# A change to a kernel

A Trainium2 kernel in Tile. Each change is traced through the code before it is run; then its result is given, and at the end why.

## The inputs

From the reference program:

~~~python
D_MODEL = 1024
BATCH = 1
SEQ = 512
DEPTH = 2
CHUNK = 64
Q_BLOCK = 128
N_HEADS = 4
HEAD_DIM = 128
BRANCH_W = N_HEADS * HEAD_DIM
RET_DK = HEAD_DIM
RET_DV = HEAD_DIM
GLA_DK = HEAD_DIM // 2
GLA_DV = HEAD_DIM
GLA_LOWRANK = 16
GLA_TAU = 16.0
FOX_D = HEAD_DIM
N_BRANCH = 3
D_FF = 2816
CONV_W = 3
ROPE_BASE = 10000.0
EPS = 1e-6
IN_SPLITS = (
    N_HEADS * RET_DK, N_HEADS * RET_DK, N_HEADS * RET_DV, N_HEADS * RET_DV,
    N_HEADS * GLA_DK, N_HEADS * GLA_DK, N_HEADS * GLA_DV, GLA_LOWRANK, N_HEADS * GLA_DV,
    N_HEADS * FOX_D, N_HEADS * FOX_D, N_HEADS * FOX_D, N_HEADS,
)
IN_W = sum(IN_SPLITS)
kernel_name = 'hybrid_ret_gla_fox_adaln_convffn'
F32 = jnp.float32
_drawn_inputs = setup_inputs
def setup_inputs(seed: int = 0) -> dict:
    key = jax.random.key(seed)
    ks = jax.random.split(key, 24)
    def nrm(k, shape, scale):
        return jax.random.normal(k, shape, F32) * scale
    L, D = DEPTH, D_MODEL
    return {
        'x': nrm(ks[0], (BATCH, SEQ, D), 1.0),
        'c': nrm(ks[1], (BATCH, D), 1.0),
        'norm1_g': 1.0 + nrm(ks[2], (L, D), 0.02),
        'norm2_g': 1.0 + nrm(ks[3], (L, D), 0.02),
        'w_ada': nrm(ks[4], (L, D, 6 * D), 0.5 * D ** -0.5),
        'b_ada': nrm(ks[5], (L, 6 * D), 0.02),
        'w_in': nrm(ks[6], (L, D, IN_W), D ** -0.5),
        'w_gla_a2': nrm(ks[7], (L, GLA_LOWRANK, N_HEADS * GLA_DK), GLA_LOWRANK ** -0.5),
        'b_gla_a': nrm(ks[8], (L, N_HEADS * GLA_DK), 0.1),
        'b_fox_f': 1.0 + nrm(ks[9], (L, N_HEADS), 0.1),
        'ret_norm_g': 1.0 + nrm(ks[10], (L, N_HEADS * RET_DV), 0.02),
        'gla_norm_g': 1.0 + nrm(ks[11], (L, GLA_DV), 0.02),
        'q_norm_g': 1.0 + nrm(ks[12], (L, FOX_D), 0.02),
        'k_norm_g': 1.0 + nrm(ks[13], (L, FOX_D), 0.02),
        'w_br': nrm(ks[14], (L, N_BRANCH, BRANCH_W, D), BRANCH_W ** -0.5),
        'w_mg': nrm(ks[15], (L, D, N_BRANCH * D), D ** -0.5),
        'b_mg': nrm(ks[16], (L, N_BRANCH * D), 0.02),
        'w_o': nrm(ks[17], (L, D, D), D ** -0.5),
        'w_up': nrm(ks[18], (L, D, 2 * D_FF), D ** -0.5),
        'w_conv': nrm(ks[19], (L, CONV_W, D_FF), CONV_W ** -0.5),
        'b_conv': nrm(ks[20], (L, D_FF), 0.02),
        'w_down': nrm(ks[21], (L, D_FF, D), D_FF ** -0.5),
    }
def setup_inputs(seed=0):
    import zlib
    import numpy as np
    out = dict(_drawn_inputs(seed))
    spreads = {}
    factors = {'norm1_g': 5.813,
     'norm2_g': 6.748,
     'b_gla_a': 7.698,
     'b_fox_f': 8.0,
     'ret_norm_g': 8.0,
     'gla_norm_g': 8.0,
     'q_norm_g': 8.0,
     'k_norm_g': 8.0,
     'b_mg': 8.0,
     'b_conv': 8.0}
    for name, (base, spread) in spreads.items():
        noise = np.random.default_rng([zlib.crc32(name.encode()), seed]).standard_normal(out[name].shape)
        drawn = base * np.exp(spread * noise) if base else spread * noise
        out[name] = jnp.asarray(drawn.astype(out[name].dtype))
    for name, factor in factors.items():
        out[name] = (out[name] * factor).astype(out[name].dtype)
    return out
~~~

## The kernel

This version passes the check below. Parts that the changes do not touch are left out, as marked.

~~~python
from contextlib import ExitStack
import concourse.bass as bass
import concourse.tile as tile
from concourse import mybir
from concourse._compat import with_exitstack
F32 = mybir.dt.float32
F32R = mybir.dt.float32r
BF16 = mybir.dt.bfloat16
AF = mybir.ActivationFunctionType
ALU = mybir.AluOpType
AX = mybir.AxisListType
E_ = ("e", 0)
P0 = ("p", 0)
P1 = ("p", 1)
P2 = ("p", 2)
L = 2
GB0 = 8
D = 1024
S = 512
NH = 4
HD = 128
DFF = 2816
KD = D // 128
KFF = DFF // 128
NB = S // 128
EPS = 1e-6
GKW = 276
UW = 1024
PC = {}
_o = 0
for _n, _w in (("g1", 8), ("g2", 8), ("bada", 48), ("bmg", 24), ("cw0", 22), ("cw1", 22), ("cw2", 22),
               ("cb", 22), ("retg", 4), ("glag", 1), ("qg", 1), ("kg", 1), ("foxb", 1)):
    PC[_n] = (_o, _w)
    _o += _w
NP = _o
CC = {}
_o = 0
for _n, _w in (("ident", 128), ("suf", 128), ("mask", 128), ("ind", 2),
               ("eps", 1), ("heps", 1), ("one", 1), ("mhalf", 1)):
    CC[_n] = (_o, _w)
    _o += _w
NC = _o
@with_exitstack
def tile_hybrid_layers(ctx: ExitStack, tc: tile.TileContext, xT, cvec, wall, wada, par, a2, cst, tabs, out):
    nc = tc.nc
    PS = bass.MemoryType.PSUM
    const = ctx.enter_context(tc.tile_pool(name="const", bufs=1))
    slots = ctx.enter_context(tc.tile_pool(name="slots", bufs=NSLOT))
    wr_p = ctx.enter_context(tc.tile_pool(name="wr", bufs=4))
    wh_p = ctx.enter_context(tc.tile_pool(name="wh", bufs=4))
    wl_p = ctx.enter_context(tc.tile_pool(name="wl", bufs=4))
    sm_p = ctx.enter_context(tc.tile_pool(name="sm", bufs=2))
    psm = ctx.enter_context(tc.tile_pool(name="psm", bufs=4, space=PS))
    psa = ctx.enter_context(tc.tile_pool(name="psa", bufs=4, space=PS))
    V, A, G, T, Q = nc.vector, nc.scalar, nc.gpsimd, nc.tensor, nc.sync
    def slot(nm, dt=F32):
        return slots.tile([128, S], dt, tag="slot", name=nm)
    def bm(nm="bm"):
        return psm.tile([128, S], F32, tag="m", name=nm)
    live = [0]
    def free(n=1):
        live[0] -= n
    def ba(nm="ba"):
        live[0] += 1
        return psa.tile([128, S], F32, tag="a", name=nm)
    C = const.tile([128, NC], F32, tag="cst", name="cst")
    def cc(n):
        o, w = CC[n]
        return C[:, o:o + w]
    P_l = [const.tile([128, NP], F32, tag=f"par{l}", name=f"par{l}") for l in range(L)]
    def pp(l, n, i=0, w=1):
        o, _ = PC[n]
        return P_l[l][:, o + i:o + i + w]
    mod = [const.tile([128, 48], F32, tag=f"mod{l}", name=f"mod{l}") for l in range(L)]
    der = [const.tile([128, 32], F32, tag=f"der{l}", name=f"der{l}") for l in range(L)]
    a2t = [const.tile([21, 256], F32, tag=f"a2{l}", name=f"a2{l}") for l in range(L)]
    cact = const.tile([128, D], F32, tag="cact", name="cact")
    crow = const.tile([1, D], F32, tag="crow", name="crow")
    ones = const.tile([128, 128], F32, tag="ones", name="ones")
    warm = const.tile([128, S], BF16, tag="warm", name="warm")
    x = [const.tile([128, S], F32, tag=f"x{k}", name=f"x{k}") for k in range(KD)]
    state = {"prep": 0, "dma": 0}
    raw, wgt = {}, {}
    NU = wall.shape[0]
    def dma_to(u):
        while state["dma"] < min(u, NU):
            i = state["dma"]
            raw[i] = wr_p.tile([128, UW], F32, tag="wr", name="wr")
            Q.dma_start(out=raw[i], in_=wall[i])
            state["dma"] += 1
    def prep_to(u):
        while state["prep"] < min(u, NU):
            i = state["prep"]
            dma_to(i + 1)
            hi = wh_p.tile([128, UW], F32R, tag="wh", name="wh")
            lo = wl_p.tile([128, UW], F32R, tag="wl", name="wl")
            r = raw.pop(i)
            A.copy(hi, r)
            V.tensor_tensor(lo, r, hi.bitcast(F32), op=ALU.subtract)
            wgt[i] = (hi, lo)
            state["prep"] += 1
    ada0 = {}
    ada_jobs = []
    ada_raw = []
    def ada_dma():
        if ada_jobs and not ada_raw:
            l, b, post = ada_jobs.pop(0)
            r = wr_p.tile([128, D], F32, tag="wr", name="ar")
            Q.dma_start(out=r, in_=wada[l * 48 + b])
            ada_raw.append((l, b, post, r))
    def ada_sum(l, b, r):
        V.scalar_tensor_tensor(out=r, in0=r, scalar=1.0, in1=cact, op0=ALU.mult, op1=ALU.mult,
                               accum_out=mod[l][:, b:b + 1])
    def ada_step():
        if ada_raw:
            l, b, post, r = ada_raw.pop(0)
            ada_sum(l, b, r)
            if post:
                post()
        ada_dma()
    def ada_need(l, sec):
        while any(j[:2] <= (l, sec * 8 + 7) for j in ada_raw + ada_jobs):
            ada_step()
    def ada_fin(l, sec, k0, k1):
        m = mod[l][:, sec * 8 + k0:sec * 8 + k1]
        b = pp(l, "bada", sec * 8 + k0, k1 - k0)
        if sec in (1, 4):
            V.scalar_tensor_tensor(out=m, in0=m, scalar=1.0, in1=b, op0=ALU.add, op1=ALU.add)
            V.tensor_tensor(m, m, pp(l, "g1" if sec == 1 else "g2", k0, k1 - k0), op=ALU.mult)
        else:
            V.tensor_tensor(m, m, b, op=ALU.add)
    for l in range(L):
        for sec in ((0, 1, 2, 3, 4, 5) if l else (2, 3, 4, 5)):
            for b in range(8):
                ada_jobs.append((l, sec * 8 + b, (lambda l=l, sec=sec: ada_fin(l, sec, 0, 8)) if b == 7 else None))
    def setup_layer(l):
        Q.dma_start(out=P_l[l], in_=par[l])
        Q.dma_start(out=a2t[l], in_=a2[l])
    def derive(l):
        d = der[l]
        V.tensor_scalar(d[:, 0:24], pp(l, "bmg", 0, 24), 0.5, None, op0=ALU.mult)
        V.tensor_scalar(d[:, 24:28], pp(l, "retg", 0, 4), 0.5, None, op0=ALU.mult)
        V.tensor_scalar(d[:, 28:29], pp(l, "glag"), 0.5, None, op0=ALU.mult)
        V.tensor_scalar(d[:, 29:30], pp(l, "qg"), float(HD) ** -0.5, None, op0=ALU.mult)
    pend = []
    active = []
    queue = []
    def flush():
        while pend:
            pend.pop(0)()
    def advance(kind):
        for g in list(active):
            t = g[1]
            if g[2] or t[0] != kind:
                continue
            if kind == "p" and live[0] + t[1] > 4:
                return
            if len(t) > 2 and not all(t[2]()):
                return
            g[2] = True
            g[1] = next(g[0], None)
            if g[1] is None:
                active.remove(g)
    def tick(n=1, fl=True):
        if fl:
            flush()
        for g in active:
            g[2] = False
        for _ in range(n):
            if queue and len(active) < 8 and tickcount[0] % rate[0] == 0:
                it = queue.pop(0)
                active.append([it, next(it), False])
        advance("e")
        advance("p")
        if ada_on[0] and tickcount[0] % 3 == 2:
            ada_step()
        tickcount[0] += 1
    tickcount = [0]
    rate = [1]
    ada_on = [True]
    def drain():
        flush()
        while active or queue:
            tick(1)
    def mm3(o, wh, wl, ah, al, first, last):
        T.matmul(o, lhsT=wh, rhs=ah, start=first, stop=False)
        T.matmul(o, lhsT=wh, rhs=al, start=False, stop=False)
        T.matmul(o, lhsT=wl, rhs=ah, start=False, stop=last)
    LA = 3
    cur = [0]
    hfree = {}
    def unit():
        u = cur[0]
        prep_to(u + 1)
        dma_to(u + LA)
        cur[0] += 1
        return wgt.pop(u)
    def ahead():
        prep_to(cur[0] + 2)
        dma_to(cur[0] + LA + 1)
    def col_block(act, evac, half=True, ticks=1):
        ahead()
        wh, wl = unit()
        o = bm()
        for kc in range(KD):
            sl = slice(kc * 128, kc * 128 + 128)
            mm3(o, wh[:, sl], wl[:, sl], act[kc][0], act[kc][1], kc == 0, kc == KD - 1)
            if kc == 3:
                tick(ticks)
        pend.append(lambda: evac(o))
        tick(ticks, False)
    HS = (slice(0, S // 2), slice(S // 2, S))
    FULL = slice(0, S)
    def square_acc(k, acc, ts=FULL):
        if k == 0:
            A.activation(acc[:, ts], x[k][:, ts], AF.Square)
        else:
            t = slot("sq")
            A.activation(t[:, ts], x[k][:, ts], AF.Square)
            V.tensor_tensor(acc[:, ts], acc[:, ts], t[:, ts], op=ALU.add)
    class Norm:
        def __init__(self, acc):
            self.acc = acc
            self.ps = bm("nrm")
            self.pb = bm("nrmb")
            self.rb = slot("rb")
            self.v = sm_p.tile([128, 4], F32, tag="v", name="v")
            self.r = sm_p.tile([128, 4], F32, tag="r", name="r")
        def sums(self, b0, b1):
            for b in range(b0, b1):
                T.matmul(self.ps[:, b:b + 1], lhsT=self.acc[:, b * 128:b * 128 + 128], rhs=ones[:, 0:1],
                         start=True, stop=True)
            v, r = self.v[:, b0:b1], self.r[:, b0:b1]
            V.tensor_scalar(v, self.ps[:, b0:b1], 1.0 / D, EPS, op0=ALU.mult, op1=ALU.add)
            G.tensor_tensor(r, v, cc("mhalf").to_broadcast([128, b1 - b0]), op=ALU.pow)
        def spread(self, b0, b1):
            for b in range(b0, b1):
                T.matmul(self.pb[:, b * 128:b * 128 + 128], lhsT=self.r[:, b:b + 1].to_broadcast([128, 128]),
                         rhs=cc("ident"), start=True, stop=True)
            ts = slice(b0 * 128, b1 * 128)
            A.copy(self.rb[:, ts], self.pb[:, ts])
    def h_alloc():
        return [(slot("hhi", F32R), slot("hlo", F32R)) for _ in range(KD)]
    def h_chunk(l, sec, k, rb, h, ts):
        Acol = mod[l][:, (sec + 1) * 8 + k:(sec + 1) * 8 + k + 1]
        Bcol = mod[l][:, sec * 8 + k:sec * 8 + k + 1]
        t = slot("ht")
        hi, lo = h[k][0][:, ts], h[k][1][:, ts]
        V.scalar_tensor_tensor(out=t[:, ts], in0=x[k][:, ts], scalar=Acol, in1=rb[:, ts], op0=ALU.mult, op1=ALU.mult)
        A.activation(hi, t[:, ts], AF.Identity, bias=Bcol)
        V.scalar_tensor_tensor(out=lo, in0=t[:, ts], scalar=Bcol, in1=hi.bitcast(F32), op0=ALU.add, op1=ALU.subtract)
    def head_group(l, sec, nm, h, half):
        live[0] += 4
        GB = GB0 if not half else 6
        banks = [bm() for _ in range(GB - 4)] + [psa.tile([128, S], F32, tag="a", name="ga") for _ in range(4)]
        got = {}
        def mms(kc, hf):
            ts = FULL if hf is None else HS[hf]
            for b in range(GB):
                f = kc * GB + b
                if f // 8 not in got:
                    ahead()
                    got[f // 8] = unit()
                wh, wl = got[f // 8]
                sl = slice((f % 8) * 128, (f % 8) * 128 + 128)
                o = banks[b][:, ts]
                st = kc == 0 and hf != 1
                sp = kc == KD - 1
                kw = {} if hf is None else {"skip_group_check": True}
                T.matmul(o, lhsT=wh[:, sl], rhs=h[kc][0][:, ts], start=st, stop=False, **kw)
                T.matmul(o, lhsT=wh[:, sl], rhs=h[kc][1][:, ts], start=False, stop=False, **kw)
                T.matmul(o, lhsT=wl[:, sl], rhs=h[kc][0][:, ts], start=False, stop=sp, **kw)
        if not half:
            prep_to(2)
            for kc in range(KD):
                sh, sc = (mod[0][:, i * 8 + kc:i * 8 + kc + 1] for i in (0, 1))
                for i, m in enumerate((sh, sc)):
                    part = sm_p.tile([128, 2], F32, tag="part", name="part")
                    for q in range(2):
                        r = ada0[kc, i, q]
                        V.scalar_tensor_tensor(out=r, in0=r, scalar=1.0, in1=cact[:, q * S:q * S + S], op0=ALU.mult,
                                               op1=ALU.mult, accum_out=part[:, q:q + 1])
                    V.scalar_tensor_tensor(out=m, in0=part[:, 0:1], scalar=1.0, in1=part[:, 1:2], op0=ALU.mult,
                                           op1=ALU.add)
                    ada_fin(0, i, kc, kc + 1)
                h_chunk(l, sec, kc, nm.rb, h, FULL)
                mms(kc, None)
        else:
            hc = lambda kc, hf: h_chunk(l, sec, kc, nm.rb, h, HS[hf])
            hc(1, 0)
            mms(0, 0)
            nm.sums(2, 4)
            hc(2, 0)
            mms(1, 0)
            nm.spread(2, 4)
            hc(0, 1)
            hc(3, 0)
            mms(2, 0)
            for kc in range(KD):
                if kc + 1 < KD:
                    hc(kc + 1, 1)
                mms(kc, 1)
                if kc + 3 < KD:
                    if kc + 4 < KD:
                        hc(kc + 4, 0)
                    mms(kc + 3, 0)
        return banks
    def tail_blocks(js, n, wof, act, upd, sq, acc, nxt):
        flush()
        os = {j: bm() for j in js}
        todo = {0: [], 1: []}
        for hf in (0, 1):
            for j in js:
                for kc in range(n):
                    def f(hf=hf, j=j, kc=kc):
                        wh, wl = wof(j, kc)
                        mm3(os[j][:, HS[hf]], wh, wl, act[kc][0][:, HS[hf]], act[kc][1][:, HS[hf]], kc == 0, kc == n - 1)
                        if kc == n - 1:
                            upd(j, os[j], HS[hf])
                            sq(j, acc, HS[hf])
                    todo[hf].append(f)
        for f in todo[0]:
            f()
        t = todo[1]
        for f in t[:7]:
            f()
        nm = Norm(acc)
        nm.sums(0, 2)
        for f in t[7:12]:
            f()
        nm.spread(0, 2)
        nxt(nm)
        for f in t[12:]:
            f()
        return nm
    def split(src, nm, scale=None):
        hi = slot(nm + "h", F32R)
        lo = slot(nm + "l", F32R)
        if scale is None:
            A.copy(hi, src)
            V.tensor_tensor(lo, src, hi.bitcast(F32), op=ALU.subtract)
        else:
            A.activation(hi, src, AF.Copy, scale=scale)
            V.scalar_tensor_tensor(out=lo, in0=src, scalar=scale, in1=hi.bitcast(F32), op0=ALU.mult, op1=ALU.subtract)
        return hi, lo
    def layer(l, nm, h):
        R = {}
        def qk_norm(i):
            raw_t = R["qk", i]
            sq = slot("qsq")
            yield E_
            A.activation(sq, raw_t, AF.Square)
            yield P1
            ps = ba("qn")
            T.matmul(ps, lhsT=ones, rhs=sq, start=True, stop=True)
            yield E_
            y, t, v = slot("qy"), sq, slot("qv")
            A.activation(y, ps, AF.Ln, bias=cc("eps"), scale=1.0 / HD)
            A.activation(v, ps, AF.Identity, bias=cc("heps"), scale=-0.5 / HD)
            A.activation(y, y, AF.Exp, scale=-0.5)
            V.tensor_tensor(t, y, y, op=ALU.mult)
            V.tensor_tensor(t, t, v, op=ALU.mult)
            free()
            V.scalar_tensor_tensor(out=y, in0=t, scalar=1.5, in1=y, op0=ALU.add, op1=ALU.mult)
            g = der[l][:, 29:30] if i < 4 else pp(l, "kg")
            V.scalar_tensor_tensor(out=raw_t, in0=raw_t, scalar=g, in1=y, op0=ALU.mult, op1=ALU.mult)
            R["qn", i] = True
        A.preload_act_table_set("natural_log_exp_and_others")
        banks = head_group(l, 0, nm, h, l > 0)
        if l == 0:
            setup_layer(1)
            derive(1)
        def qk_evac(i):
            def f(o):
                R["qk", i] = slot("qk")
                if i % 2:
                    A.copy(R["qk", i], o)
                else:
                    V.tensor_copy(R["qk", i], o)
                queue.append(qk_norm(i))
            return f
        ahead()
        for i, o in enumerate(banks):
            qk_evac(i)(o)
        free(4)
        def tok_group(nunits, kper, width, evac):
            flush()
            os = [bm() for _ in range(NB)]
            k = 0
            for _ in range(nunits):
                ahead()
                wh, wl = unit()
                for kk in range(min(kper, KD - k)):
                    ws = slice(kk * width, kk * width + width)
                    for b in range(NB):
                        bs = slice(b * 128, b * 128 + 128)
                        o = os[b][:, 0:width]
                        T.matmul(o, lhsT=h[k][0][:, bs], rhs=wh[:, ws], start=k == 0, stop=False)
                        T.matmul(o, lhsT=h[k][0][:, bs], rhs=wl[:, ws], start=False, stop=False)
                        T.matmul(o, lhsT=h[k][1][:, bs], rhs=wh[:, ws], start=False, stop=k == KD - 1)
                    k += 1
                    if kk == 0:
                        tick()
                tick(1, False)
            for b in range(NB):
                pend.append(lambda b=b: evac(b, os[b]))
        def v_evac(nm):
            def f(b, o):
                R[nm, b] = slot(nm)
                if b % 2:
                    A.copy(R[nm, b], o)
                else:
                    V.tensor_copy(R[nm, b], o)
            return f
        def gk_evac(b, o):
            if b == 0:
                R["gk"] = [slot("gk"), slot("gk")]
                R["sml"] = sm_p.tile([128, NB, 20], F32, tag="sml", name="sml")
            A.copy(R["gk"][b // 2][:, (b % 2) * 256:(b % 2) * 256 + 256], o[:, 0:256])
            V.tensor_copy(R["sml"][:, b, :], o[:, 256:276])
            if b == NB - 1:
                queue.append(gates_item())
                queue.append(la_item(0))
                queue.append(la_item(1))
                for hh in range(NH):
                    for ib in range(NB):
                        queue.append(fox_item(hh, ib))
        def gates_item():
            yield P1
# ... lines 430 to 436 left out
            V.tensor_copy(gl[0:20, :], ps[0:20, :])
            free()
            e = slot("fe")
            m = slot("fm")
            fb = pp(l, "foxb")[0:4]
            A.activation(e[0:4], gl[0:4], AF.Abs, bias=fb)
            A.activation(e[0:4], e[0:4], AF.Exp, scale=-1.0)
            A.activation(e[0:4], e[0:4], AF.Ln, bias=cc("one")[0:4])
            V.tensor_scalar(m[0:4], gl[0:4], fb, 0.0, op0=ALU.add, op1=ALU.min)
            yield E_
            V.tensor_tensor(m[0:4], m[0:4], e[0:4], op=ALU.subtract)
            V.memset(e[0:4], 1.0)
            cum = slot("cum")
            V.tensor_tensor_scan(cum[0:4], e[0:4], m[0:4], 0.0, op0=ALU.mult, op1=ALU.add)
            yield P1
            pc = ba("cumc")
            for b in range(NB):
                T.transpose(pc[:, b * 4:b * 4 + 4], in_=cum[0:4, b * 128:b * 128 + 128],
                            identity=cc("ident")[0:4, 0:4])
            cb = [slot("cumb") for _ in range(NH)]
            for hh in range(NH):
                Q.dma_start(out=cb[hh], in_=cum[hh:hh + 1, None, :].to_broadcast([1, 128, S]))
            yield E_
            R["cumc"] = sm_p.tile([128, 16], F32, tag="cumc", name="cumc")
            V.tensor_copy(R["cumc"], pc[:, 0:16])
            free()
            R["cumb"] = cb
        R["la"] = [None, None]
        R["kd"] = [None, None]
        R["an"] = [None, None]
        def la_item(bp):
            yield ("p", 1, lambda: ["glrT" in R])
            ps = ba("la")
            for j in range(2):
                b = 2 * bp + j
                T.matmul(ps[:, j * 256:j * 256 + 256], lhsT=R["glrT"][0:21, b * 128:b * 128 + 128], rhs=a2t[l],
                         start=True, stop=True)
            yield E_
            e, la = slot("lae"), slot("la")
            A.activation(e, ps, AF.Abs)
            A.activation(e, e, AF.Exp, scale=-1.0)
            A.activation(e, e, AF.Ln, bias=cc("one"))
            V.tensor_scalar(la, ps, 0.0, None, op0=ALU.min)
            free()
            yield E_
            V.tensor_tensor(la, la, e, op=ALU.subtract)
            yield P2
            pS, pa = ba("laS"), ba("lan")
# ... lines 485 to 494 left out
            an = sm_p.tile([128, 8], F32, tag=f"an{bp}", name="an")
# ... lines 496 to 501 left out
        def fox_item(hh, ib):
# ... lines 503 to 509 left out
            st = sm_p.tile([128, 3], F32, tag="fst", bufs=6, name="fst")
# ... lines 511 to 539 left out
        def rot_evac(nm, i):
            def f(o):
                r = slot(nm)
                t = slot("rt")
                V.tensor_tensor(t[0:64], o[64:128], R["sin"][0:64], op=ALU.mult)
                V.tensor_tensor(t[64:128], o[0:64], R["sin"][64:128], op=ALU.mult)
                V.tensor_tensor(r, o, R["cos"], op=ALU.mult)
                V.tensor_tensor(r, r, t, op=ALU.add)
                R[nm, i] = r
            return f
        def gate_evac(nm, i):
            def f(o):
                g = slot(nm)
                A.activation(g, o, AF.Tanh, scale=0.5)
                V.scalar_tensor_tensor(out=g, in0=g, scalar=1.0, in1=o, op0=ALU.add, op1=ALU.mult)
                R[nm, i] = g
            return f
        def gq_evac(i):
            def f(o):
                R["gq", i] = slot("gq")
                A.activation(R["gq", i], o, AF.Copy, scale=0.125)
            return f
# ... lines 562 to 605 left out
        def gla_item(hh):
# ... lines 607 to 617 left out
            st = sm_p.tile([128, 8], F32, tag="gst", bufs=4, name="gst")
# ... lines 619 to 628 left out
        def ret_item(hh, jb):
# ... lines 630 to 651 left out
            st = sm_p.tile([128, 12], F32, tag="rst", bufs=4, name="rst")
# ... lines 653 to 663 left out
            G.tensor_tensor(st[:, 8:12], st[:, 4:8], cc("mhalf").to_broadcast([128, 4]), op=ALU.pow)
            yield ("e", 0, lambda: [("rg", hh) in R])
            yield from head_out(0, hh, os, st[:, 8:12], st[:, 0:4], der[l][:, 24 + hh:25 + hh], R["rg", hh])
        for i in range(len(banks), 8):
            col_block(h, qk_evac(i))
        tok_group(4, 2, 512, v_evac("fv"))
        tok_group(3, 3, GKW, gk_evac)
        R["cos"], R["sin"] = slot("cos"), slot("sin")
        Q.dma_start(out=R["cos"], in_=tabs[0])
        Q.dma_start(out=R["sin"], in_=tabs[1])
# ... lines 674 to 678 left out
        for p in range(2):
            for half in range(2):
                queue.append(kv_item(p, half))
        for i in range(4):
            col_block(h, rot_evac("rk", i))
        for i in range(4):
            col_block(h, gate_evac("gg", i))
        for hh in range(NH):
            queue.append(gla_item(hh))
        tok_group(4, 2, 512, v_evac("rv"))
        for hh in range(NH):
# ... lines 690 to 693 left out
        for hh in range(NH):
            for jb in range(NB):
                queue.append(ret_item(hh, jb))
        mixed = [None] * KD
        ma = [None] * KD
        order = (2, 1, 0)
        for bi, br in enumerate(order):
            if bi == 2:
                for _ in range(200):
                    if not (queue or active):
                        break
                    tick()
            while ("br", br, NH - 1) not in R:
                tick()
            for pr in range(KD // 2):
                gts = {}
                def sg_evac(i, j, gts=gts):
                    def f(o):
                        g = slot("mg")
                        A.activation(g, o, AF.Tanh, scale=0.5, bias=der[l][:, i * 8 + j:i * 8 + j + 1])
                        gts[j] = g
                    return f
                for j in (2 * pr, 2 * pr + 1):
                    col_block(h, sg_evac(br, j))
                ahead()
                wh, wl = unit()
                for jj in range(2):
                    j = 2 * pr + jj
                    o = bm()
                    for kc in range(NH):
                        sl = slice((jj * 4 + kc) * 128, (jj * 4 + kc) * 128 + 128)
                        bh, bl = R["br", br, kc]
                        mm3(o, wh[:, sl], wl[:, sl], bh, bl, kc == 0, kc == NH - 1)
                    def y_evac(o=o, j=j, bi=bi, gts=gts):
                        if bi == 0:
                            mixed[j] = slot("mix")
                            V.scalar_tensor_tensor(out=mixed[j], in0=gts[j], scalar=1.0, in1=o, op0=ALU.add,
                                                   op1=ALU.mult)
                        else:
                            g = gts[j]
                            V.scalar_tensor_tensor(out=g, in0=g, scalar=1.0, in1=o, op0=ALU.add, op1=ALU.mult)
                            V.tensor_tensor(mixed[j], mixed[j], g, op=ALU.add)
                            if bi == 2:
                                ma[j] = split(mixed[j], "mx", 0.5)
                    if jj:
                        tick(1, False)
                    pend.append(y_evac)
        flush()
        drain()
        h.clear()
        def updater(sec):
            def f(j, o, ts=FULL):
                V.scalar_tensor_tensor(out=x[j][:, ts], in0=o[:, ts], scalar=mod[l][:, sec * 8 + j:sec * 8 + j + 1],
                                       in1=x[j][:, ts], op0=ALU.mult, op1=ALU.add)
            return f
        upd = updater(2)
        ada_need(l, 2)
        acc2 = slot("acc")
        NT = 2
        for j in range(KD - NT):
            def up_evac(o, j=j):
                upd(j, o)
                square_acc(j, acc2)
            col_block(ma, up_evac)
        tw = {}
        for j in range(KD - NT, KD):
            ahead()
            tw[j] = unit()
        ada_need(l, 3)
        ada_need(l, 4)
        h2 = h_alloc()
        def first_h(sec, ll, hh):
            return lambda nm: h_chunk(ll, sec, 0, nm.rb, hh, HS[0])
        nm2 = tail_blocks(range(KD - NT, KD), KD,
                          lambda j, kc: (tw[j][0][:, kc * 128:kc * 128 + 128], tw[j][1][:, kc * 128:kc * 128 + 128]),
                          ma, upd, square_acc, acc2, first_h(3, l, h2))
        act = [None] * KFF
        def ff_evac(j, pu, pg):
            t = slot("fu")
            A.activation(t, pu, AF.Identity, bias=pp(l, "cb", j), scale=pp(l, "cw2", j))
            V.scalar_tensor_tensor(out=t[:, 1:S], in0=pu[:, 0:S - 1], scalar=pp(l, "cw1", j), in1=t[:, 1:S],
                                   op0=ALU.mult, op1=ALU.add)
            V.scalar_tensor_tensor(out=t[:, 2:S], in0=pu[:, 0:S - 2], scalar=pp(l, "cw0", j), in1=t[:, 2:S],
                                   op0=ALU.mult, op1=ALU.add)
            A.activation(t, t, AF.Silu)
            V.tensor_tensor(t, t, pg, op=ALU.mult)
            act[j] = split(t, "fa")
        fb = head_group(l, 3, nm2, h2, True)
        ahead()
        for j in range(3):
            pend.append(lambda j=j: ff_evac(j, fb[2 * j], fb[2 * j + 1]))
        free(4)
        for j in range(3, KFF):
            hold = {}
            def pu_evac(o, hold=hold):
                hold["u"] = o
            def pg_evac(o, hold=hold, j=j):
                ff_evac(j, hold["u"], o)
            col_block(h2, pu_evac)
            col_block(h2, pg_evac)
        flush()
        h2.clear()
        upd5 = updater(5)
        ada_need(l, 5)
        last = l == L - 1
        acc3 = None if last else slot("acc")
        got = {}
        def wd(j, kc):
            f = j * KFF + kc
            if f // 8 not in got:
                ahead()
                got[f // 8] = unit()
            sl = slice((f % 8) * 128, (f % 8) * 128 + 128)
            return got[f // 8][0][:, sl], got[f // 8][1][:, sl]
        def store(j, ts=FULL):
            Q.dma_start(out=out[j * 128:j * 128 + 128, ts], in_=x[j][:, ts])
        for j in range(KD if last else KD - 1):
            o = bm()
            for kc in range(KFF):
                wh, wl = wd(j, kc)
# ... lines 814 to 816 left out
            def dn_evac(o=o, j=j):
                upd5(j, o)
                if last:
                    store(j)
                else:
                    square_acc(j, acc3)
            pend.append(dn_evac)
        flush()
        if last:
            return None, None
        ada_need(l + 1, 0)
        ada_need(l + 1, 1)
        hn = h_alloc()
        return tail_blocks([KD - 1], KFF, wd, act, upd5, square_acc, acc3, first_h(0, l + 1, hn)), hn
    with tc.manual_schedule():
        V.memset(warm, 0.0)
        V.memset(ones, 1.0)
        Q.dma_start(out=crow, in_=cvec)
        for k in range(KD):
            Q.dma_start(out=x[k], in_=xT[k * 128:k * 128 + 128, :])
        setup_layer(0)
        h = h_alloc()
        for k in range(KD):
            for i in range(2):
                for q in range(2):
                    ada0[k, i, q] = slot("ad")
                    Q.dma_start(out=ada0[k, i, q], in_=wada[i * 8 + k, :, q * S:q * S + S])
            if k == 0:
                Q.dma_start(out=C, in_=cst)
            dma_to(k + 1 if k < 3 else 4)
        wps = bm("warm")
        def heat(n):
            for _ in range(n):
                T.matmul(wps, lhsT=warm[:, 0:128], rhs=warm, start=True, stop=True)
        for i in range(2):
            pc = bm("cb")
            T.matmul(pc, lhsT=ones[0:1, :], rhs=crow[0:1, i * S:i * S + S], start=True, stop=True)
            A.activation(cact[:, i * S:i * S + S], pc, AF.Silu)
        heat(14)
        acc = slot("acc")
        for k in range(KD):
            square_acc(k, acc)
        nm = Norm(acc)
        nm.sums(0, 4)
        heat(3)
        nm.spread(0, 4)
        heat(6)
        derive(0)
        for l in range(L):
            nm, h = layer(l, nm, h)
NSLOT = 63
def _layout(inputs):
    import numpy as np
    f = {k: np.asarray(v) for k, v in inputs.items()}
    w_in = f["w_in"]
    offs = {}
    o = 0
    for n, w in (("rq", 512), ("rk", 512), ("rv", 512), ("rg", 512), ("gq", 256), ("gk", 256), ("gv", 512),
                 ("glr", 16), ("gg", 512), ("fq", 512), ("fk", 512), ("fv", 512), ("ff", 4)):
        offs[n] = (o, o + w)
        o += w
    def blk(w, j):
        m = w[:, j * 128:(j + 1) * 128]
        return m.reshape(-1, 128, 128)
    units = []
    def put(tiles):
        units.append(np.concatenate(list(tiles), axis=1))
    for l in range(L):
        sec = {n: w_in[l][:, a:b] for n, (a, b) in offs.items()}
        qk = np.concatenate([sec["fq"], sec["fk"]], axis=1)
        gb = 6 if l else GB0
        flat = [blk(qk, b)[k] for k in range(KD) for b in range(gb)]
        for i in range(0, len(flat), 8):
            put(flat[i:i + 8])
        for b in range(gb, 8):
            put(blk(qk, b))
        def tok(w, kper):
            wd = w.shape[1]
            for k0 in range(0, KD, kper):
                t = [w[k * 128:(k + 1) * 128] for k in range(k0, min(k0 + kper, KD))]
                n = sum(a.shape[1] for a in t)
                if n < UW:
                    t.append(np.zeros((128, UW - n), np.float32))
                put(t)
        def cols(w):
            for j in range(w.shape[1] // 128):
                put(blk(w, j))
        tok(sec["fv"], 2)
        tok(np.concatenate([sec["gk"], sec["ff"], sec["glr"]], axis=1), 3)
        cols(sec["gq"])
        tok(sec["gv"], 2)
        cols(sec["rq"])
        cols(sec["rk"])
        cols(sec["gg"])
        tok(sec["rv"], 2)
        cols(sec["rg"])
        for br in (2, 1, 0):
            wg = f["w_mg"][l][:, br * D:(br + 1) * D]
            wb = f["w_br"][l, br]
            for pr in range(KD // 2):
                put(blk(wg, 2 * pr))
                put(blk(wg, 2 * pr + 1))
# ... lines 919 to 922 left out
        grp = [blk(w, j) for j in range(3) for w in (wu, wg)]
        flat = [grp[b][k] for k in range(KD) for b in range(6)]
        for i in range(0, 48, 8):
            put(flat[i:i + 8])
        for j in range(3, KFF):
            put(blk(wu, j))
            put(blk(wg, j))
        tiles = [t for j in range(KD) for t in blk(f["w_down"][l], j)]
        for i in range(0, len(tiles), 8):
            put(tiles[i:i + 8])
    wall = np.stack(units)
    wada = np.ascontiguousarray(f["w_ada"].transpose(0, 2, 1)).reshape(L * 48, 128, D)
    par = np.zeros((L, 128, NP), np.float32)
    def pcol(l, n, v):
        a, w = PC[n]
        par[l, :, a:a + w] = v.reshape(w, 128).T
    for l in range(L):
        pcol(l, "g1", f["norm1_g"][l])
        pcol(l, "g2", f["norm2_g"][l])
        pcol(l, "bada", f["b_ada"][l])
        pcol(l, "bmg", f["b_mg"][l])
        for i in range(3):
            pcol(l, f"cw{i}", f["w_conv"][l, i])
        pcol(l, "cb", f["b_conv"][l])
        pcol(l, "retg", f["ret_norm_g"][l])
        pcol(l, "glag", f["gla_norm_g"][l])
# ... lines 949 to 953 left out
    a2[:, 20] = f["b_gla_a"]
    cst = np.zeros((128, NC), np.float32)
    def cput(n, v):
        a, w = CC[n]
        cst[:, a:a + w] = v
    ar = np.arange(128)
    same = (ar[:, None] // 64) == (ar[None, :] // 64)
# ... lines 961 to 980 left out
    for hh in range(NH):
# ... lines 982 to 987 left out
def kernel(**inputs):
# ... lines 989 to 995 left out
    args = [nc.dram_tensor(n, a.shape, _mybir.dt.from_np(a.dtype), kind="ExternalInput").ap() for n, a in arrays.items()]
    out = nc.dram_tensor("out", (D, S), _mybir.dt.float32, kind="ExternalOutput").ap()
# ... lines 998 to 1002 left out
~~~

## The check

Each version is built for the chip and then run in the instruction-level simulator with its race detector on. The run must end, and the outputs must be finite and agree with the reference within bounds. A version can fail by a data race, a semaphore race, a deadlock, NaN or inf, wrong values, a read of memory that it has not written, or a refusal by the build. The simulator fills memory that was never written with NaN and refuses most reads of bytes that still belong to an earlier tile. Tile gives a tile its slot at its first write; tiles of one tag take their slots in the order in which the code first writes them, while other ready work may be reordered; a deadlock over slots is found when the kernel is built. The race detector takes semaphore waits and drains, with what follows from them, as order. Queue order serves between TensorE's matmuls and transposes, except in the row-tile case below; on another engine it does not order a compute instruction's write after an earlier compute instruction's read, whatever the distance. It also counts as data races, when nothing orders them, two engines on one PSUM bank and 32-partition quadrant, reads included; two matmuls from different row tiles of one tiling mode into one bank and quadrant; and two Pool instructions in which different Q7 cores both read or both write the same 16 partitions, the cores being counted from each operand's start partition. A wait on an engine's compute instruction covers its earlier compute instructions. Most reads of SBUF or PSUM bytes last written under another tensor's name are refused, padding included.

## Change 1, to the kernel above

~~~diff
--- before.py
+++ after.py
@@ -15,6 +15,7 @@
 P2 = ("p", 2)
 L = 2
 GB0 = 8
+NA = 3
 D = 1024
 S = 512
 NH = 4
@@ -50,8 +51,8 @@
     wh_p = ctx.enter_context(tc.tile_pool(name="wh", bufs=4))
     wl_p = ctx.enter_context(tc.tile_pool(name="wl", bufs=4))
     sm_p = ctx.enter_context(tc.tile_pool(name="sm", bufs=2))
-    psm = ctx.enter_context(tc.tile_pool(name="psm", bufs=4, space=PS))
-    psa = ctx.enter_context(tc.tile_pool(name="psa", bufs=4, space=PS))
+    psm = ctx.enter_context(tc.tile_pool(name="psm", bufs=8 - NA, space=PS))
+    psa = ctx.enter_context(tc.tile_pool(name="psa", bufs=NA, space=PS))
     V, A, G, T, Q = nc.vector, nc.scalar, nc.gpsimd, nc.tensor, nc.sync
     def slot(nm, dt=F32):
         return slots.tile([128, S], dt, tag="slot", name=nm)
@@ -153,7 +154,7 @@
             t = g[1]
             if g[2] or t[0] != kind:
                 continue
-            if kind == "p" and live[0] + t[1] > 4:
+            if kind == "p" and live[0] + t[1] > NA:
                 return
             if len(t) > 2 and not all(t[2]()):
                 return
@@ -241,18 +242,34 @@
             A.copy(self.rb[:, ts], self.pb[:, ts])
     def h_alloc():
         return [(slot("hhi", F32R), slot("hlo", F32R)) for _ in range(KD)]
-    def h_chunk(l, sec, k, rb, h, ts):
+    def h_a(l, sec, k, rb, h, ts):
         Acol = mod[l][:, (sec + 1) * 8 + k:(sec + 1) * 8 + k + 1]
         Bcol = mod[l][:, sec * 8 + k:sec * 8 + k + 1]
         t = slot("ht")
-        hi, lo = h[k][0][:, ts], h[k][1][:, ts]
         V.scalar_tensor_tensor(out=t[:, ts], in0=x[k][:, ts], scalar=Acol, in1=rb[:, ts], op0=ALU.mult, op1=ALU.mult)
-        A.activation(hi, t[:, ts], AF.Identity, bias=Bcol)
-        V.scalar_tensor_tensor(out=lo, in0=t[:, ts], scalar=Bcol, in1=hi.bitcast(F32), op0=ALU.add, op1=ALU.subtract)
+        A.activation(h[k][0][:, ts], t[:, ts], AF.Identity, bias=Bcol)
+        return t
+    def h_b(l, sec, k, t, h, ts):
+        Bcol = mod[l][:, sec * 8 + k:sec * 8 + k + 1]
+        V.scalar_tensor_tensor(out=h[k][1][:, ts], in0=t[:, ts], scalar=Bcol, in1=h[k][0][:, ts].bitcast(F32),
+                               op0=ALU.add, op1=ALU.subtract)
+    def ada0_sums(kc):
+        for i in range(2):
+            part = sm_p.tile([128, 2], F32, tag="part", bufs=4, name="part")
+            for q in range(2):
+                r = ada0[kc, i, q]
+                V.scalar_tensor_tensor(out=r, in0=r, scalar=1.0, in1=cact[:, q * S:q * S + S], op0=ALU.mult,
+                                       op1=ALU.mult, accum_out=part[:, q:q + 1])
+            m = mod[0][:, i * 8 + kc:i * 8 + kc + 1]
+            G.tensor_tensor(m, part[:, 0:1], part[:, 1:2], op=ALU.add)
+            G.tensor_tensor(m, m, pp(0, "bada", i * 8 + kc), op=ALU.add)
+            if i:
+                G.tensor_scalar(m, m, 1.0, None, op0=ALU.add)
+                G.tensor_tensor(m, m, pp(0, "g1", kc), op=ALU.mult)
     def head_group(l, sec, nm, h, half):
-        live[0] += 4
+        live[0] += NA
         GB = GB0 if not half else 6
-        banks = [bm() for _ in range(GB - 4)] + [psa.tile([128, S], F32, tag="a", name="ga") for _ in range(4)]
+        banks = [bm() for _ in range(GB - NA)] + [psa.tile([128, S], F32, tag="a", name="ga") for _ in range(NA)]
         got = {}
         def mms(kc, hf):
             ts = FULL if hf is None else HS[hf]
@@ -271,38 +288,44 @@
                 T.matmul(o, lhsT=wh[:, sl], rhs=h[kc][1][:, ts], start=False, stop=False, **kw)
                 T.matmul(o, lhsT=wl[:, sl], rhs=h[kc][0][:, ts], start=False, stop=sp, **kw)
         if not half:
-            prep_to(2)
+            ada0_sums(0)
+            t = h_a(l, sec, 0, nm.rb, h, FULL)
+            prep_to(1)
+            ada0_sums(1)
+            h_b(l, sec, 0, t, h, FULL)
             for kc in range(KD):
-                sh, sc = (mod[0][:, i * 8 + kc:i * 8 + kc + 1] for i in (0, 1))
-                for i, m in enumerate((sh, sc)):
-                    part = sm_p.tile([128, 2], F32, tag="part", name="part")
-                    for q in range(2):
-                        r = ada0[kc, i, q]
-                        V.scalar_tensor_tensor(out=r, in0=r, scalar=1.0, in1=cact[:, q * S:q * S + S], op0=ALU.mult,
-                                               op1=ALU.mult, accum_out=part[:, q:q + 1])
-                    V.scalar_tensor_tensor(out=m, in0=part[:, 0:1], scalar=1.0, in1=part[:, 1:2], op0=ALU.mult,
-                                           op1=ALU.add)
-                    ada_fin(0, i, kc, kc + 1)
-                h_chunk(l, sec, kc, nm.rb, h, FULL)
+                if kc + 1 < KD:
+                    t = h_a(l, sec, kc + 1, nm.rb, h, FULL)
+                    if kc + 2 < KD:
+                        ada0_sums(kc + 2)
+                    h_b(l, sec, kc + 1, t, h, FULL)
                 mms(kc, None)
         else:
-            hc = lambda kc, hf: h_chunk(l, sec, kc, nm.rb, h, HS[hf])
-            hc(1, 0)
+            hq = [(1, 0), (2, 0), (0, 1), (3, 0), (1, 1)]
+            for kc in range(2, KD):
+                hq += [(kc + 2, 0)] * (kc + 2 < KD) + [(kc, 1)]
+            hp = []
+            def hc(n=1):
+                for _ in range(n):
+                    if hq:
+                        kc, hf = hq.pop(0)
+                        hp.append((kc, hf, h_a(l, sec, kc, nm.rb, h, HS[hf])))
+                    if hp and (len(hp) > 1 or not hq):
+                        kc, hf, t = hp.pop(0)
+                        h_b(l, sec, kc, t, h, HS[hf])
+            hc(2)
             mms(0, 0)
             nm.sums(2, 4)
-            hc(2, 0)
+            hc()
             mms(1, 0)
             nm.spread(2, 4)
-            hc(0, 1)
-            hc(3, 0)
+            hc(2)
             mms(2, 0)
             for kc in range(KD):
-                if kc + 1 < KD:
-                    hc(kc + 1, 1)
+                hc()
                 mms(kc, 1)
+                hc()
                 if kc + 3 < KD:
-                    if kc + 4 < KD:
-                        hc(kc + 4, 0)
                     mms(kc + 3, 0)
         return banks
     def tail_blocks(js, n, wof, act, upd, sq, acc, nxt):
@@ -365,7 +388,6 @@
             g = der[l][:, 29:30] if i < 4 else pp(l, "kg")
             V.scalar_tensor_tensor(out=raw_t, in0=raw_t, scalar=g, in1=y, op0=ALU.mult, op1=ALU.mult)
             R["qn", i] = True
-        A.preload_act_table_set("natural_log_exp_and_others")
         banks = head_group(l, 0, nm, h, l > 0)
         if l == 0:
             setup_layer(1)
@@ -380,9 +402,10 @@
                 queue.append(qk_norm(i))
             return f
         ahead()
+        A.preload_act_table_set("natural_log_exp_and_others")
         for i, o in enumerate(banks):
             qk_evac(i)(o)
-        free(4)
+        free(NA)
         def tok_group(nunits, kper, width, evac):
             flush()
             os = [bm() for _ in range(NB)]
@@ -763,7 +786,7 @@
         ada_need(l, 4)
         h2 = h_alloc()
         def first_h(sec, ll, hh):
-            return lambda nm: h_chunk(ll, sec, 0, nm.rb, hh, HS[0])
+            return lambda nm: h_b(ll, sec, 0, h_a(ll, sec, 0, nm.rb, hh, HS[0]), hh, HS[0])
         nm2 = tail_blocks(range(KD - NT, KD), KD,
                           lambda j, kc: (tw[j][0][:, kc * 128:kc * 128 + 128], tw[j][1][:, kc * 128:kc * 128 + 128]),
                           ma, upd, square_acc, acc2, first_h(3, l, h2))
@@ -782,7 +805,7 @@
         ahead()
         for j in range(3):
             pend.append(lambda j=j: ff_evac(j, fb[2 * j], fb[2 * j + 1]))
-        free(4)
+        free(NA)
         for j in range(3, KFF):
             hold = {}
             def pu_evac(o, hold=hold):
@@ -835,32 +858,32 @@
         for k in range(KD):
             Q.dma_start(out=x[k], in_=xT[k * 128:k * 128 + 128, :])
         setup_layer(0)
+        Q.dma_start(out=C, in_=cst)
         h = h_alloc()
         for k in range(KD):
             for i in range(2):
                 for q in range(2):
                     ada0[k, i, q] = slot("ad")
                     Q.dma_start(out=ada0[k, i, q], in_=wada[i * 8 + k, :, q * S:q * S + S])
-            if k == 0:
-                Q.dma_start(out=C, in_=cst)
             dma_to(k + 1 if k < 3 else 4)
         wps = bm("warm")
         def heat(n):
             for _ in range(n):
                 T.matmul(wps, lhsT=warm[:, 0:128], rhs=warm, start=True, stop=True)
+        pc = [bm("cb"), bm("cb")]
         for i in range(2):
-            pc = bm("cb")
-            T.matmul(pc, lhsT=ones[0:1, :], rhs=crow[0:1, i * S:i * S + S], start=True, stop=True)
-            A.activation(cact[:, i * S:i * S + S], pc, AF.Silu)
-        heat(14)
+            T.matmul(pc[i], lhsT=ones[0:1, :], rhs=crow[0:1, i * S:i * S + S], start=True, stop=True)
+        heat(12)
         acc = slot("acc")
         for k in range(KD):
+            if k in (0, 2):
+                A.activation(cact[:, k // 2 * S:k // 2 * S + S], pc[k // 2], AF.Silu)
             square_acc(k, acc)
         nm = Norm(acc)
         nm.sums(0, 4)
         heat(3)
         nm.spread(0, 4)
-        heat(6)
+        heat(5)
         derive(0)
         for l in range(L):
             nm, h = layer(l, nm, h)
~~~

### Trace

1. The diff, hunk by hunk.
   - `NA = 3`: pool `psm` (tag "m") goes from 4 to 5 PSUM banks, `psa` (tag "a") from 4 to 3. The gate in `advance` uses `NA`.
   - `h_chunk` is split into `h_a` (VectorE product into `t`, ScalarE write of hi) and `h_b` (VectorE write of lo).
   - `ada0_sums` is new: tag "part" with `bufs=4`, and the `mod[0]` columns are finished on GpSimd.
   - `head_group`: bank split `GB - NA` / `NA`. The `not half` path is pipelined by one chunk, and the `half` path runs from a list `hq` with a delayed list `hp`.
   - The activation-table preload moves after `head_group`; `free(4)` becomes `free(NA)`.
   - `first_h` calls `h_a`, then `h_b`.
   - Prologue: the `cst` DMA moves earlier, there are two live "cb" banks, the Silu calls move into the square loop, and the heat counts change.

2. PSUM banks. The total stays 5 + 3 = 8. In the prologue, tag "m" holds `wps`, two `pc`, `nm.ps` and `nm.pb`, which is 5. Layer 0's `head_group` wants 8 - 3 = 5 from "m" and 3 from "a", and all five earlier tiles have had their last access by then (`heat(5)` is emitted before `layer`). In the half path, GB = 6 takes 3 from "m" while `nm.ps` and `nm.pb` still await `sums(2, 4)` and `spread(2, 4)`: 3 + 2 = 5. The tail's `os` banks have had their last read emitted. It fits exactly.

3. Could the gate `live[0] + t[1] > NA` stop an item for ever? The printed items ask for 1 or 2 banks. `la_item` calls `free()` before `yield P2`, so 0 + 2 ≤ 3 is reachable. `fox_item`, `gla_item`, `ret_item` and `kv_item` are partly left out, so their requests are not judged. At the sec 3 group, `free(NA)` comes before the pended evacuations. The queue was drained, though, and the next `col_block` needs only a fourth "m" bank before its `tick` flushes.

4. `ada0_sums`. `G.tensor_tensor(m, part[:, 0:1], part[:, 1:2], op=ALU.add)` uses SBUF only, so the PSUM ban on GpSimd does not apply. The arithmetic is (p0 + p1) + b. For i = 1 it adds 1.0 and multiplies by g1, which equals the old `ada_fin` up to rounding. All operands start at partition 0, so each Q7 core keeps its own 16 partitions. Tile generates the waits from VectorE to GpSimd to ScalarE and VectorE. `par0` is loaded by `setup_layer(0)`.

5. SBUF in bytes per partition:
   - slots 63·2048 = 129024; wr/wh/wl 12·4096 = 49152; x 16384; cact and crow 8192; warm and ones 1536.
   - cst 1568 padded; par 1472; mod 384; der 256; a2 2048. Subtotal 210016.
   - Printed `sm` tags with 32-byte padding: v 64, r 64, part 128, sml 640, cumc 128, an 128, fst 192, gst 128, rst 256, which is 1728.
   - The total is 211744 against about 208 KiB = 212992. The growth is 64 bytes. Left-out lines may add tiles, but nothing printed overflows.

6. The `not half` loop by hand. Before the loop: sums(0), h_a(0), prep_to(1), sums(1), h_b(0). Trip kc = 0: h_a(1), sums(2), h_b(1), mms(0). Trip kc = 3: h_a(4), sums(5), h_b(4), mms(3). Trip kc = 6: h_a(7), no sums, h_b(7), mms(6). Trip kc = 7: mms(7) only. Every `mod` column and every hi/lo pair precedes its reader. `nm.spread(0, 4)` has written all of `rb` in the prologue. `ahead()` inside `mms` does prep_to(2), so starting with prep_to(1) loses nothing. This path closes.

7. The half path: the list. `hq` starts (1,0), (2,0), (0,1), (3,0), (1,1). The loop then adds (4,0), (2,1), (5,0), (3,1), (6,0), (4,1), (7,0), (5,1), (6,1), (7,1). That is 15 entries, and with (0,0) from `first_h` all 16 halves are covered.

8. The half path: what does each call read, and has `rb` been written?
   - `tail_blocks` makes a fresh `Norm(acc)`, hence a fresh `self.rb = slot("rb")`, and calls `nm.sums(0, 2)` and `nm.spread(0, 2)`. The copy `A.copy(self.rb[:, ts], self.pb[:, ts])` then writes columns 0:256 only.
   - `hc(2)`: the first call pops (1,0) and runs h_a(1,0); `hp` has length 1 and `hq` is not empty, so there is no h_b. The second call pops (2,0), runs h_a(2,0), then h_b(1,0). Both read `rb[:, 0:256]`, which is written.
   - `mms(0, 0)`, then `nm.sums(2, 4)`, which writes `nm.ps`, `v` and `r` but not `rb`.
   - `hc()`: it pops the third entry, (0,1), and runs `h_a(l, sec, 0, nm.rb, h, HS[1])`. Its instruction has `in1=rb[:, ts]` with ts = 256:512.
   - `mms(1, 0)`, and only then `nm.spread(2, 4)`, the sole writer of `rb[:, 256:512]`.

9. Is there any other writer of those columns? `rb` belongs to this `Norm`, and its only writes are in `spread`, for (0, 2) and (2, 4). The old order was `hc(2, 0)`, `mms(1, 0)`, `nm.spread(2, 4)`, `hc(0, 1)`, with the read after the write. The new pipeline starts each `h_a` one call earlier, and `hc()` before `spread` therefore reaches the first second-half entry. Tile orders accesses as the code emits them, so the later `spread` becomes a write after this read and cannot supply it.

10. What do the bytes hold? The slot is one of 63 recycled "slot" tiles. By the sec 3 group of layer 0 these have served many tiles, so columns 256:512 most likely carry an earlier tile's bytes, last written under another name; otherwise they were never written. Either way the read is refused before the value can spread as NaN or as a wrong number. It recurs at layer 1's groups.

11. Remaining places. Later `hc` calls run after `spread(2, 4)`. In the kc loop, `hc()` then `mms(kc, 1)`: h_b lags h_a by one call. After `hc(2)`, lo of (0,1) and (2,0) is written; at kc = 0, h_a(1,1) and h_b(3,0) precede `mms(3, 0)`. At kc = 1, the first `hc` runs h_a(4,0) and h_b(1,1) before `mms(1, 1)`, and the second runs h_a(2,1) and h_b(4,0) before `mms(4, 0)`. This is consistent. `first_h` keeps the old order. Moving the table preload changes no data by itself. Both `pc` banks are written before their Silu reads.

12. Weighing. The PSUM count, space, GpSimd finish and layer 0 first group close on printed lines. One fault is certain on every schedule: h_a(0,1) reads `rb[:, 256:512]` before its only write is emitted, first met in layer 0's sec 3 head group. The forecast is a refused read of memory not written by this tile.

Verdict before the run: it reads memory that it has not written, or goes out of bounds (chance of passing: 3 in 100).

### Result

The version read memory that it had not written, or went out of bounds.

~~~text
RuntimeError: Attempt to read data for sbuf tensor rb_4464 (id: 698) accessed memory that's potentially conflicting with
  - mg_3793 (line 58, id: 594)
~~~

## Trying a fix

Step 8 found this fault: `rb_4464` (id 698) is the `rb` whose columns 256:512 `hc()` reads before `nm.spread(2, 4)`. Step 10's recycled slot is shown by `mg_3793` (id 594), from `slot` at line 58. The third entry must be a first-half one.

~~~diff
--- before.py
+++ after.py
@@ -302,5 +302,5 @@
                 mms(kc, None)
         else:
-            hq = [(1, 0), (2, 0), (0, 1), (3, 0), (1, 1)]
+            hq = [(1, 0), (2, 0), (3, 0), (0, 1), (1, 1)]
             for kc in range(2, KD):
                 hq += [(kc + 2, 0)] * (kc + 2 < KD) + [(kc, 1)]
~~~

The three `h_a` calls before `nm.spread(2, 4)` now read only `rb` columns 0:256. The next `hc(2)` writes lo of (3, 0) and (0, 1) before `mms(0, 1)` and `mms(3, 0)`. Later entries keep their places, and (7, 1) is finished at kc = 5. All 15 entries remain, with no new tile or bank. What is left is a fault in later code that the first one hid, which seems unlikely. Chance of passing: 92 in 100.

The patched version passed the check.

The run confirms the reordered `hq`; the patched version was not run on a chip. The patch cures the fault and gives up no part of the change, only the early place of `(0, 1)`. The try's "must be a first-half one" is too strong: emitting `nm.spread(2, 4)` before that lone `hc()` would also mend the read. The printed code shows no second place with this slip.

## Why change 1 failed

The deciding rule comes from the check: most reads of bytes last written under another tile's name are refused, this one included. Before the change, `hc(0, 1)` came after `nm.spread(2, 4)`, so the second half of `rb` was written before its first read. A chip would be harmed too (not run): by the code's own order, stale bytes would enter hi and lo.

The trace in hindsight. Step 8 decided it, and step 10's guess of an earlier tile's bytes is borne out by the message. Step 11 is false. It says "at kc = 0, h_a(1,1) and h_b(3,0)"; five calls precede the loop, so those two run in the fifth, inside `hc(2)`. At kc = 0 the two calls run h_a(4,0) with h_b(1,1), then h_a(2,1) with h_b(4,0). It places these at kc = 1 ("the first `hc` runs h_a(4,0) and h_b(1,1)"); there the calls run h_a(5,0) with h_b(2,1), then h_a(3,1) with h_b(5,0). Its conclusion of consistency survives. Step 3 left the partly unseen items unjudged; the patched version's pass closes bank split and space for the check.

To carry over. When a producer step is pulled one call earlier by a software pipeline, list each call's popped entry against the writes of every half of its inputs, here `rb` before and after `nm.spread(2, 4)`.
